# A change to a kernel

A Trainium2 kernel in raw Bass. Each change is traced through the code before it is run; then its result is given, and at the end why.

## The inputs

From the reference program:

~~~python
D_MODEL = 1024
BATCH = 1
SEQ = 256
DEPTH = 4
N_MIXERS = 3
HEAD_DIM = 64
PLE_DIM = 256
D_FF = 4 * D_MODEL
NORM_EPS = 1e-6
NEG_INF = -1e30
Q_BLOCK = 128
REL_BUCKETS = 32
REL_MAX_DIST = 128
REL_HEADS = D_MODEL // HEAD_DIM
DA_HEADS = D_MODEL // (2 * HEAD_DIM)
DA_IN = 3 * D_MODEL
NSA_HEADS = D_MODEL // HEAD_DIM
NSA_KV_GROUPS = 4
NSA_GROUP_SIZE = NSA_HEADS // NSA_KV_GROUPS
NSA_CMP_LEN = 32
NSA_CMP_STRIDE = 16
NSA_CMP_HIDDEN = 256
NSA_SEL_LEN = 64
NSA_TOP_N = 16
NSA_WINDOW = 512
NSA_Q_CHUNK = 64
NSA_FORCE_SCORE = 1e4
NSA_KV_DIM = NSA_KV_GROUPS * HEAD_DIM
NSA_IN = NSA_HEADS * HEAD_DIM + 6 * NSA_KV_DIM + 3 * NSA_HEADS
FOX_HEADS = D_MODEL // HEAD_DIM
FOX_IN = 3 * D_MODEL + FOX_HEADS
N_DA = (DEPTH + 2) // 3
N_NSA = (DEPTH + 1) // 3
N_FOX = DEPTH // 3
DEPTH_2 = 2
D_FF_2 = 2816
SSD_EXPAND = 2
SSD_D_INNER = SSD_EXPAND * D_MODEL
SSD_HEAD_DIM = 64
SSD_HEADS = SSD_D_INNER // SSD_HEAD_DIM
SSD_GROUPS = 4
SSD_HPG = SSD_HEADS // SSD_GROUPS
def setup_inputs(seed=0):
    out = dict(first_inputs(seed))
    for name, value in second_inputs(seed + 1).items():
        if name != "x":
            out[name + "_2"] = value
    return out
def setup_inputs(seed=0):
    import zlib
    import numpy as np
    out = dict(_drawn_inputs(seed))
    spreads = {}
    factors = {'da_subln': 2.905,
     'ln_ffn1_2': 8.0,
     'ln_mix_2': 7.162,
     'conv_b_2': 30.361,
     'd_skip_2': 28.112,
     'ssd_norm_2': 39.371,
     'q_lora_norm_2': 8.0,
     'kv_lora_norm_2': 8.0,
     'q_norm_2': 8.0,
     'k_norm_2': 8.0,
     'ln_ffn2_2': 8.0}
    for name, (base, spread) in spreads.items():
        noise = np.random.default_rng([zlib.crc32(name.encode()), seed]).standard_normal(out[name].shape)
        drawn = base * np.exp(spread * noise) if base else spread * noise
        out[name] = __import__('jax').numpy.asarray(drawn.astype(out[name].dtype))
    for name, factor in factors.items():
        out[name] = (out[name] * factor).astype(out[name].dtype)
    return out
~~~

## The kernel

This version passes the check below. Parts that the changes do not touch are left out, as marked.

~~~python
import math
from contextlib import ExitStack, contextmanager
import numpy as np
import concourse.bass as bass
from concourse import mybir
from concourse.alu_op_type import AluOpType as ALU
F32 = mybir.dt.float32
F32R = mybir.dt.float32r
I32 = mybir.dt.int32
ACT = mybir.ActivationFunctionType
AX = mybir.AxisListType
P = 128
D = 1024
S = 256
NT = S // P
DC = D // P
DEPTH = 4
NEG = -1.0e30
EPS = 1e-6
NS = 4
BLK = 2048
H64 = 16
NB = 32
NCMP = (S - 32) // 16 + 1
# ... lines 25 to 32 left out
        self.eng, self.n, self.per, self.i, self.last = eng, {}, {}, None, None
        self.m = 0
    def adds(self, s, k=1):
        self.n[s] = self.n.get(s, 0) + k
        self.last = s
        return k
    def skip(self, s, k=1):
        self.n[s] = self.n.get(s, 0) + k
    def sofar(self, s, back=0):
        v = self.n.get(s, 0) - back
        if self.i is not None and self.per.get(s, 0):
            return self.i * self.per[s] + v
        return v
    def next(self, s, k=1):
        self.skip(s, k)
        return self.sofar(s)
    def seen(self, s, back=0):
        if self.n.get(s, 0) - back <= 0 and self.i is not None:
            raise ValueError(f"{s.name}: the first turn would wait for nothing")
        return self.n.get(s, 0) - back > 0
    @contextmanager
    def loop(self, turns, per):
        start = dict(self.n)
        with self.eng.Fori(0, turns) as i:
            self.i, self.per = i, per
            yield i
        got = {s: v - start.get(s, 0) for s, v in self.n.items() if v != start.get(s, 0)}
        if got != {s: v for s, v in per.items() if v}:
            raise ValueError(f"a turn adds { {s.name: v for s, v in got.items()} }, stated { {s.name: v for s, v in per.items()} }")
        for s, v in per.items():
            self.n[s] = start.get(s, 0) + turns * v
        self.i, self.per = None, {}
# ... lines 65 to 81 left out
    mask = np.concatenate([np.zeros((P, P), np.float32), tri], axis=1)
# ... lines 83 to 97 left out
def build(nc, d, out, stop=None):
    ctx = ExitStack()
    with ctx:
        sb = lambda n, s, dt=F32: ctx.enter_context(nc.sbuf_tensor(n, s, dt))
        sem = lambda n: ctx.enter_context(nc.semaphore(n))
# ... lines 103 to 106 left out
        yT = sb("yT", [P, DC, S])
        ah = sb("ah", [P, DC, S], F32R)
        al = sb("al", [P, DC, S], F32R)
        ar = sb("ar", [P, 14336])
        ar_r = sb("ar_r", [P, 4096], F32R)
        ident = sb("ident", [P, P])
        ones = sb("ones", [P, P])
        cinv = sb("cinv", [P, 32])
        mask = sb("mask", [P, S])
# ... lines 116 to 122 stand in the diff
        s_raw = [sem(f"s_raw{n}") for n in range(NS)]
        s_hi = sem("s_hi")
        s_lo = sem("s_lo")
        s_mm = sem("s_mm")
# ... lines 127 to 133 left out
        s_ev = sem("s_ev")
        s_evd = sem("s_evd")
        s_a = sem("s_a")
        s_d = sem("s_d")
# ... lines 138 to 157 left out
        s_ptl = sem("s_ptl")
# ... lines 159 to 165 stand in the diff
        s_e = sem("s_e")
        s_pt = sem("s_pt")
        s_pc = sem("s_pc")
        s_o = sem("s_o")
        s_od = sem("s_od")
# ... lines 171 to 176 left out
        s_wo = sem("s_wo")
# ... lines 178 to 180 left out
        s_mix = sem("s_mix")
        s_mixp = sem("s_mixp")
        s_mixa = sem("s_mixa")
        scratch = nc.dram_tensor("bias_rows", [H64, 512], F32, kind="Internal").ap()
        bias_kept = nc.dram_tensor("bias_kept", [P, H64 * S], F32, kind="Internal").ap()
        def view(t, at, shape):
            n = math.prod(shape[1:])
            v = t[:, at:at + n]
            if len(shape) == 2:
                return v
            names = "abcd"[:len(shape) - 1]
            return v.rearrange(f"p ({' '.join(names)}) -> p {' '.join(names)}", **{c: s for c, s in zip(names[1:], shape[2:])})
# ... lines 193 to 202 stand in the diff
        hh = view(ar_r, 0, [P, 4, 2, S])
# ... lines 204 to 211 left out
        bank = lambda b: ps[:, b, :].rearrange("p (g t) -> p g t", g=2)
# ... lines 213 to 231 left out
        def sp_wide(E, w, cols, kc=DC):
# ... lines 233 to 286 left out
        def pe_T(E, xa, xb, b0, s, cols=S, kc=DC, k0=0, first=True, final=True, width=S, between=None):
# ... lines 288 to 300 left out
        def pe_pair(E, b0, s, after=None, xa=ah, xb=al, first=True, final=True):
# ... lines 302 to 314 left out
        def pe_rows(E, xa, xb, out, s, cols=512, kcs=(4, 4)):
# ... lines 316 to 332 left out
        def pe_sums(E, pair, pairs, b, at=0):
# ... lines 334 to 350 left out
        epsc = sm[:, 612:613]
# ... lines 352 to 357 left out
        def act_normed(E, nch, b, oh, mid=0, hi=0):
# ... lines 359 to 366 left out
        def dve_normed(E, src, gcol, nch, b, oh, ol, mid=0, lo=0):
# ... lines 368 to 382 left out
        def act_scaled(E, gcol, squares=True, his=()):
# ... lines 384 to 440 left out
        def pe_down(E, u, n, s, after=None):
# ... lines 442 to 560 left out
            def square(j):
                if normed:
                    E.eng.wait_ge(s_x, E.next(s_x, 2))
                    act_square(E, j, xT[:, 2 * j:2 * j + 2, :])
# ... lines 565 to 575 left out
        def dve_ple(E, gcol=None):
# ... lines 577 to 663 left out
        def dve_added(E, scale, gcol=None, los=(0, 0, 0, 1), s=s_x):
            for b in range(4):
                x = xT[:, 2 * b:2 * b + 2, :]
                E.eng.wait_ge(s_md, E.next(s_md))
                nc.vector.scalar_tensor_tensor(out=x, in0=bank(4 + b), scalar=scale, in1=x, op0=ALU.mult, op1=ALU.add).then_inc(s, E.adds(s, 2))
                if gcol is not None and b:
                    dve_scaled(E, gcol, 2 * b - 2)
                    dve_scaled(E, gcol, 2 * b - 1)
                if gcol is not None and b == 3:
                    dve_scaled(E, gcol, DC - 2)
                    dve_scaled(E, gcol, DC - 1)
                for _ in range(los[b]):
# ... lines 676 to 823 stand in the diff
                E.eng.wait_ge(s_tp, E.next(s_tp))
                for c in (2 * b, 2 * b + 1):
                    sc = scale(c) if callable(scale) else scale
                    last = nc.scalar.activation(oh[:, c, :], bank(b)[:, c % 2, :], ACT.Copy, scale=sc)
                last.then_inc(s_uh, E.adds(s_uh))
        def dve_turn(E, scale=1.0, oh=None, ol=None):
            oh, ol = (ah, al) if oh is None else (oh, ol)
# ... lines 831 to 952 left out
        def sp_qkv(E, w, between=None):
# ... lines 954 to 969 left out
        def act_qkv(E):
            for j in range(8):
                act_copy(E, [qk[:, 2 * (j % 4):2 * (j % 4) + 2, j // 4, :]], j % 4)
            for h in range(2):
                act_hi(E)
                for q in range(NT):
                    E.eng.wait_ge(s_mm, E.next(s_mm))
                    nc.scalar.activation(vv[:, q, 512 * h:512 * h + 512], ps[:, 4 + 2 * h + q, :], ACT.Copy).then_inc(s_ev, E.adds(s_ev))
                act_hi(E)
        def dve_qkv(E):
# ... lines 980 to 1002 stand in the diff
            E.eng.dma_start(prow[:, :, :], d["p"][layer, 0].rearrange("(q p) n -> p q n", p=P)).then_inc(s_p, 16)
            sp_cols(E, d["ple_w"][layer], D, 2)
            sp_strips(E, d["ple_gate_w"][layer])
        onesw = ones[:, 0:1].to_broadcast([P, S])
# ... lines 1007 to 1022 left out
        def pe_fox(E):
            ev = E.n.get(s_ev, 0)
            pe_qkv(E)
            E.eng.wait_ge(s_ev, ev + 5)
            pe_narrow(E, 16, 8, ah, al, 0, s_mm)
# ... lines 1028 to 1035 stand in the diff
            nc.scalar.activation(fx[0:H64, :], ps[0:H64, 0, 0:S], ACT.Identity, bias=bfc[0:H64, :]).then_inc(s_ev, E.adds(s_ev))
            act_hi(E)
            E.eng.wait_ge(s_mix, E.next(s_mix))
            nc.scalar.activation(fn[0:H64, :], fn[0:H64, :], ACT.Exp).then_inc(s_a, E.adds(s_a))
            E.eng.wait_ge(E.last, E.sofar(E.last))
            nc.scalar.activation(fn[0:H64, :], fn[0:H64, :], ACT.Ln, bias=1.0).then_inc(s_mixa, E.adds(s_mixa))
            act_attention(E, 8)
            act_turn(E)
        def dve_fox(E):
# ... lines 1045 to 1049 left out
            E.eng.wait_ge(s_mixa, E.next(s_mixa))
# ... lines 1051 to 1056 left out
            nc.vector.tensor_scalar(fc[h, :], fc[h, :], -8.0, None, ALU.mult).then_inc(s_d, E.adds(s_d))
            E.eng.wait_ge(E.last, E.sofar(E.last))
# ... lines 1059 to 1065 stand in the diff
            E.eng.dma_start(bias.rearrange("p h k -> p (h k)"), bias_kept).then_inc(s_rows, 16)
        qn = lambda c: qk[:, c, 0, :]
        vsel = view(ar, 4096, [P, NT, DC, 64])
        vwin = view(ar, 5120, [P, NT, DC, 64])
        kwin = view(ar, 13056, [P, 4, S])
        kk = [view(ar, 10240, [P, 4, 16, 16]), view(ar, 11264, [P, 4, 16, 16])]
        yf = yT[:, :, :].rearrange("p c t -> p (c t)")
# ... lines 1073 to 1077 left out
        pc = view(ar, 11264, [P, 32, 32])
# ... lines 1079 to 1081 left out
        def sp_nsa(E):
# ... lines 1083 to 1088 left out
            for h in range(2):
                v = wv(raw, E.m % NS, 512, 4)
                src = w[512 * h:512 * h + 512, :].rearrange("(k p) n -> p k n", p=P)
# ... lines 1092 to 1096 left out
        def pe_nsa(E):
# ... lines 1098 to 1127 left out
            for q in range(NT):
                for h in range(H64):
                    lo, a = slice(64 * (h % 2), 64 * (h % 2) + 64), (q * 8 + h // 2) * 16
# ... lines 1131 to 1134 left out
            for q in range(NT):
# ... lines 1136 to 1140 left out
                for g in range(4):
                    last = nc.tensor.transpose(ps[:, 5, g * P:(g + 1) * P], pc[:, q * 16 + 4 * g:q * 16 + 4 * g + 4, :].rearrange("p h n -> p (h n)"), ident[:, :])
                last.then_inc(s_mixp, E.adds(s_mixp))
                E.eng.wait_ge(s_mixa, E.next(s_mixa))
                for g in range(4):
# ... lines 1146 to 1154 stand in the diff
            for v in range(2):
                E.eng.wait_ge(s_mm, E.next(s_mm))
                dst = kk[v].rearrange("p g a b -> p g (a b)")
                for g in range(4):
                    src = ps[64 * (g % 2):64 * (g % 2) + 64, 4 + v, S * (g // 2):S * (g // 2) + S]
                    nc.scalar.activation(dst[0:64, g, :], src, ACT.Copy)
# ... lines 1161 to 1163 left out
            for v in range(2):
                E.eng.wait_ge(s_mm, E.next(s_mm))
                for g in range(4):
                    src = ps[64 * (g % 2):64 * (g % 2) + 64, 6 + v, S * (g // 2):S * (g // 2) + S]
# ... lines 1168 to 1197 left out
            nc.scalar.activation(ge, gz, ACT.Exp, scale=-2.0 * math.sqrt(2.0 / math.pi)).then_inc(s_mixa, E.adds(s_mixa))
# ... lines 1199 to 1204 left out
            last.then_inc(s_mixa, E.adds(s_mixa))
            E.skip(s_mixp)
            E.eng.wait_ge(s_mix, E.next(s_mix))
            nc.scalar.activation(pc[:, :, 0:NCMP], pc[:, :, 0:NCMP], ACT.Exp).then_inc(s_mixa, E.adds(s_mixa))
            E.skip(s_mix)
            for q in range(NT):
                E.eng.wait_ge(s_mixp, E.next(s_mixp))
# ... lines 1212 to 1219 stand in the diff
                dve_lo(E)
            nc.vector.tensor_scalar(gates[:, :, :], gates[:, :, :], 1.0, None, ALU.add).then_inc(s_d, E.adds(s_d))
            E.eng.wait_ge(E.last, E.sofar(E.last))
            nc.vector.reciprocal(gates[:, :, :], gates[:, :, :]).then_inc(s_d, E.adds(s_d))
            for v in range(2):
                for a in range(16):
                    src = kk[v][:, :, a // 8:a // 8 + NCMP, 2 * (a % 8)].rearrange("p g n -> p n g")
# ... lines 1227 to 1265 left out
            nc.vector.tensor_reduce(csm[:, :], p15, AX.X, ALU.add).then_inc(s_d, E.adds(s_d))
            E.eng.wait_ge(E.last, E.sofar(E.last))
            nc.vector.reciprocal(csm[:, :], csm[:, :]).then_inc(s_d, E.adds(s_d))
# ... lines 1269 to 1271 left out
            for q in range(NT):
                last = nc.vector.tensor_tensor(pc[:, 16 * q:16 * q + 16, 0:NCMP], pc[:, 16 * q:16 * q + 16, 0:NCMP],
                                               cmaskv[:, q, 0:NCMP].unsqueeze(1).to_broadcast([P, 16, NCMP]), ALU.mult)
            last.then_inc(s_d, E.adds(s_d))
            E.eng.wait_ge(E.last, E.sofar(E.last))
            nc.vector.tensor_tensor(p15, p15, csm[:, :].unsqueeze(2).to_broadcast([P, 32, NCMP]), ALU.mult).then_inc(s_mix, E.adds(s_mix))
            for q in range(NT):
                E.skip(s_mixa)
# ... lines 1280 to 1292 stand in the diff
        cin = view(ar, 6144, [P, 2, 2, 260])
# ... lines 1294 to 1355 left out
        def pe_ssd(E):
# ... lines 1357 to 1387 left out
            for g in range(4):
# ... lines 1389 to 1398 left out
                for q in range(NT):
# ... lines 1400 to 1402 left out
                    if q == 0:
                        last.then_inc(s_o, E.adds(s_o))
                        nc.tensor.matmul(ps[:, 1, :], brow2[:, g, :], xdw.rearrange("p h n -> p (h n)"), start=True, stop=True).then_inc(s_mixp, E.adds(s_mixp))
                    else:
                        E.eng.wait_ge(s_pc, E.next(s_pc))
                        nc.tensor.matmul(ps[:, 1, :], bct[:, 1, g, P:S], stt[:, :], start=True, stop=True).then_inc(s_o, E.adds(s_o))
# ... lines 1409 to 1415 left out
            E.skip(s_mix, 2)
# ... lines 1417 to 1427 stand in the diff
        xrows = lambda h: xs[:, :, 2 * h:2 * h + 2, :].rearrange("p q a n -> p q (a n)")
        def act_ssd(E):
            E.eng.wait_ge(s_tp, E.next(s_tp))
            nc.scalar.activation(cw[:, :], ps[:, 6, 0:120], ACT.Copy, scale=0.5).then_inc(s_mixa, E.adds(s_mixa))
            E.eng.wait_ge(s_mixa, E.sofar(s_mixa))
            for i in range(13):
                if i < 12:
                    src = bank(i % 4)
# ... lines 1436 to 1623 left out
        vm = view(ar, 0, [P, NT, 4, 2, P])
        qkn = view(ar, 2048, [P, 8, 2, S])
        qkr = view(ar, 6144, [P, 4, 2, S])
        rows = view(ar, 10240, [P, NT, 8, 192])
        cqT = view(ar, 4096, [P, 4, S])
# ... lines 1629 to 1636 stand in the diff
        invf = yf[:, 1536:1568]
# ... lines 1638 to 1643 left out
        def pe_to_T(E):
            E.eng.wait_ge(s_mix, E.next(s_mix))
            for b in range(4):
# ... lines 1647 to 1649 left out
                last.then_inc(s_tp, E.adds(s_tp))
            for b in range(2):
# ... lines 1652 to 1655 left out
                last.then_inc(s_tp, E.adds(s_tp))
            E.skip(s_ev, 6)
        def act_to_T(E, a):
            for b in range(4):
                E.eng.wait_ge(s_tp, E.next(s_tp))
                nc.scalar.activation(qkn[:, 2 * b:2 * b + 2, a, :], bank(b), ACT.Copy).then_inc(s_ev, E.adds(s_ev))
# ... lines 1662 to 1682 stand in the diff
            pe_T(E, ah, al, 2, s_mm)
# ... lines 1684 to 1716 left out
            E.skip(s_mix)
# ... lines 1718 to 1725 stand in the diff
            for b in range(4):
# ... lines 1727 to 1732 left out
        def act_mla(E, gcol):
            E.eng.wait_ge(s_mm, E.next(s_mm))
            nc.scalar.activation(sq[:, 4:6, :], bank(2), ACT.Square).then_inc(s_sq, E.adds(s_sq))
# ... lines 1736 to 1750 left out
            for b in range(2):
                for q in range(NT):
                    for n in range(2):
                        E.eng.wait_ge(s_mm, E.next(s_mm))
                        src = ps[:, 4 * b + 2 * q + n, :].rearrange("p (h a n) -> p h a n", h=2, a=2)
                        j = 2 * b + n
                        nc.scalar.activation(rows[:, q, 2 * j:2 * j + 2, 0:P], src[:, :, 0, :], ACT.Copy)
                        nc.scalar.activation(vm[:, q, j], src[:, :, 1, :], ACT.Copy).then_inc(s_ev, E.adds(s_ev))
                act_hi(E)
            E.eng.wait_ge(s_mix, E.next(s_mix))
            nc.scalar.activation(trig[:, :, :, :], trig[:, :, :, :], ACT.Sin).then_inc(s_mixa, E.adds(s_mixa))
            for a in (1, 0):
                E.eng.wait_ge(s_mix, E.next(s_mix))
                nc.scalar.activation(s16[:, :], s16[:, :], ACT.Sqrt).then_inc(s_mixa, E.adds(s_mixa))
                E.skip(s_mix)
                act_to_T(E, a)
                if a == 1:
                    for b in range(3):
                        for q in range(NT):
                            E.eng.wait_ge(s_mm, E.next(s_mm))
                            nc.scalar.activation(rows.rearrange("p q h n -> p q (h n)")[:, q, 512 * b:512 * b + 512], ps[:, 2 * b + q, :], ACT.Copy).then_inc(s_ev, E.adds(s_ev))
                        act_hi(E)
            E.eng.wait_ge(s_ev, E.sofar(s_ev))
            nc.scalar.activation(sm[:, 600:601], sm[:, 0:1], ACT.Copy).then_inc(s_wo, E.adds(s_wo))
            act_attention(E, 4)
            act_turn(E, 1.0, bh)
            for _ in range(4):
                act_hi(E)
# ... lines 1779 to 1838 left out
        def dve_mla(E, gcol):
# ... lines 1840 to 1849 left out
            for q in range(NT):
                last = nc.vector.tensor_copy(rows[:, q, :, P:192], krr[:, q, :].unsqueeze(1).to_broadcast([P, 8, 64]))
# ... lines 1852 to 1854 left out
            for b in range(3):
# ... lines 1856 to 1862 stand in the diff
            def low(c):
# ... lines 1864 to 1931 left out
        def _(eng):
# ... lines 1933 to 1946 left out
        def _(eng):
# ... lines 1948 to 1951 left out
        def _(eng):
            E = Track(eng)
            pe_start(E)
            for layer in range(DEPTH):
                if layer % 3 == 0:
# ... lines 1957 to 1966 stand in the diff
                    pe_fox(E)
# ... lines 1968 to 1976 left out
        def _(eng):
# ... lines 1978 to 1981 left out
            for layer in range(DEPTH):
                if layer:
                    act_normed(E, DC, 0, ah, hi=1)
                if layer % 3 == 0:
# ... lines 1986 to 1992 stand in the diff
                    act_nsa(E)
# ... lines 1994 to 2007 left out
        def _(eng):
# ... lines 2009 to 2012 left out
            for layer in range(DEPTH):
                if layer:
                    dve_normed(E, xT, g1(layer, 0), DC, 3, ah, al, lo=1)
                if layer % 3 == 0:
                    lamL[0] = layer // 3
                    dve_qkv(E)
                    if layer == 0:
                        dve_lam_end(E)
                        E.skip(s_rows, 16)
# ... lines 2022 to 2028 stand in the diff
# ... lines 2029 to 2058 left out
~~~

## The check

Each version is built for the chip and then run in the instruction-level simulator with its race detector on. The run must end, and the outputs must be finite and agree with the reference within bounds. A version can fail by a data race, a semaphore race, a deadlock, NaN or inf, wrong values, a read of memory that it has not written, or a refusal by the build. The simulator fills memory that was never written with NaN and refuses most reads of bytes that still belong to an earlier tile. The race detector takes semaphore waits and drains, with what follows from them, as order. Queue order serves between TensorE's matmuls and transposes, except in the row-tile case below; on another engine it does not order a compute instruction's write after an earlier compute instruction's read, whatever the distance. It also counts as data races, when nothing orders them, two engines on one PSUM bank and 32-partition quadrant, reads included; two matmuls from different row tiles of one tiling mode into one bank and quadrant; and two Pool instructions in which different Q7 cores both read or both write the same 16 partitions, the cores being counted from each operand's start partition. A wait on an engine's compute instruction covers its earlier compute instructions. Most reads of SBUF or PSUM bytes last written under another tensor's name are refused, padding included.

## Change 1, to the kernel above

~~~diff
--- before.py
+++ after.py
@@ -116,7 +116,7 @@
         gT = sb("gT", [P, P])
         g2 = sb("g2", [P, P])
         st = sb("st", [P, S])
-        sm = sb("sm", [P, 616])
+        sm = sb("sm", [P, 652])
         ps = ctx.enter_context(nc.psum_tensor("ps", [P, 8, 512], F32))
         s_const = sem("s_const")
         s_rows = sem("s_rows")
@@ -159,7 +159,7 @@
         s_sg = sem("s_sg")
         s_x = sem("s_x")
         s_tp = sem("s_tp")
-        s_stg = sem("s_stg")
+        s_hn = sem("s_hn")
         s_sc = sem("s_sc")
         s_scd = sem("s_scd")
         s_mx = sem("s_mx")
@@ -193,10 +193,9 @@
         qk = view(ar, 0, [P, DC, 2, S])
         vv = view(ar, 4096, [P, NT, D])
         bias = view(ar, 6144, [P, H64, S])
-        scb = view(ar, 10240, [P, 2, 384])
-        eb = view(ar, 11008, [P, 2, 384])
+        scb = view(ar, 10240, [P, 2, 2, 384])
         ptb = view(ar, 11776, [P, 2, 384])
-        stg = view(ar, 12544, [P, 2, S])
+        otmp = view(ar, 12544, [P, 2, 2, P])
         fcm = view(ar, 6144, [P, H64, S])
         orow = yT[:, :, :].rearrange("p c t -> p (c t)").rearrange("p (q n) -> p q n", q=NT)
         rr = view(ar, 13312, [P, 2, 2, S])
@@ -676,148 +675,157 @@
                     dve_lo(E)
         v4 = vv.rearrange("p q (j n) -> p q j n", n=P)
         o4 = orow.rearrange("p q (j n) -> p q j n", n=P)
-        nm, sums, rs = view(sm, 0, [P, 2, 2]), view(sm, 4, [P, 2, 2]), view(sm, 8, [P, 2, 2])
+        nm, sums, rs = view(sm, 616, [P, 2, 2, 2]), view(sm, 624, [P, 3, 2, 2]), view(sm, 636, [P, 2, 2, 2])
         lamn = view(sm, 12, [P, 2])
         lamL = [0]
         gates = view(sm, 16, [P, NT, 48])
         g6 = gates.rearrange("p q (j c b) -> p q j c b", c=2, b=3)
         COLS = ((0, P), (P, 384))
-        def pe_scores(E, fox=None):
-            E.eng.wait_ge(s_stg, E.next(s_stg))
-            if E.seen(s_scd):
-                E.eng.wait_ge(s_scd, E.sofar(s_scd))
-            for c in range(2):
-                lo = slice(64 * c, 64 * c + 64)
-                for q, (a, b) in enumerate(COLS):
-                    o, keys = ps[:, c, a:b], slice(0, b - a)
-                    if fox is not None:
-                        nc.tensor.matmul(o, ones[:, :], fcm[:, 2 * fox + c, keys], start=True, stop=False)
-                    last = nc.tensor.matmul(o, stg[lo, 0, q * P:(q + 1) * P], stg[lo, 1, keys], start=fox is None, stop=True)
-                last.then_inc(s_sc, E.adds(s_sc))
-            E.skip(s_scd, 2)
-        def pe_values(E, j, shared, wide=64, v=None):
-            E.eng.wait_ge(s_e, E.next(s_e))
-            for c in range(2):
-                for n in range(3):
-                    last = nc.tensor.transpose(ps[:, 2 + c, n * P:(n + 1) * P], eb[:, c, n * P:(n + 1) * P], ident[:, :])
-                last.then_inc(s_pt, E.adds(s_pt))
-            if E.seen(s_od):
-                E.eng.wait_ge(s_od, E.sofar(s_od))
-            for c in range(2):
-                E.eng.wait_ge(s_pc, E.next(s_pc))
-                if v is not None:
-                    val = lambda t: v(t, j, c)
-                elif wide == P:
-                    val = lambda t: vv[:, t, :].rearrange("p (h n) -> p h n", n=P)[:, 2 * j + c, :]
-                else:
-                    val = lambda t: v4[:, t, j, :] if shared else v4[:, t, j, 64 * c:64 * c + 64]
-                w = P if shared else wide
-                nc.tensor.matmul(ps[:, 4 + c, 0:w], ptb[:, c, 0:P], val(0), start=True, stop=True)
-                nc.tensor.matmul(ps[:, 4 + c, P:P + w], ptb[:, c, P:2 * P], val(0), start=True, stop=False)
-                last = nc.tensor.matmul(ps[:, 4 + c, P:P + w], ptb[:, c, 2 * P:], val(1), start=False, stop=True)
-                last.then_inc(s_o, E.adds(s_o))
-            E.skip(s_od, 2)
-        def act_exp(E):
-            E.eng.wait_ge(s_mx, E.next(s_mx))
-            for c in range(2):
-                for q, (a, b) in enumerate(COLS):
-                    last = nc.scalar.activation(eb[:, c, a:b], scb[:, c, a:b], ACT.Exp, bias=nm[:, c, q:q + 1], accum_out=sums[:, c, q:q + 1])
-            last.then_inc(s_e, E.adds(s_e))
-        def act_pt(E):
-            if E.seen(s_o):
-                E.eng.wait_ge(s_o, E.sofar(s_o))
-            for c in range(2):
+        def pe_attention(E, n, score, value, wide, last=None):
+            scd, e, pc, od = (E.n.get(s, 0) for s in (s_scd, s_e, s_pc, s_od))
+            def scores(j):
+                if j >= 2:
+                    E.eng.wait_ge(s_scd, scd + j - 1)
+                for c in range(2):
+                    for q, (a, b) in enumerate(COLS):
+                        mm = score(j, c, slice(q * P, (q + 1) * P), slice(0, b - a), ps[:, 2 * (j % 2) + c, a:b])
+                mm.then_inc(s_sc, E.adds(s_sc))
+            def turn(j):
+                E.eng.wait_ge(s_e, e + j + 1)
+                for c in range(2):
+                    for t in range(3):
+                        mm = nc.tensor.transpose(ps[:, 4 + c, t * P:(t + 1) * P], scb[:, j % 2, c, t * P:(t + 1) * P], ident[:, :])
+                mm.then_inc(s_pt, E.adds(s_pt))
+            def values(j):
+                E.eng.wait_ge(s_pc, pc + j + 1)
+                if j >= 2:
+                    E.eng.wait_ge(s_od, od + j - 1)
+                for c in range(2):
+                    o = ps[:, 6 + j % 2, c * S:(c + 1) * S]
+                    nc.tensor.matmul(o[:, 0:wide], ptb[:, c, 0:P], value(j, c, 0), start=True, stop=True)
+                    nc.tensor.matmul(o[:, P:P + wide], ptb[:, c, P:2 * P], value(j, c, 0), start=True, stop=False)
+                    mm = nc.tensor.matmul(o[:, P:P + wide], ptb[:, c, 2 * P:], value(j, c, 1), start=False, stop=True)
+                mm.then_inc(s_o, E.adds(s_o))
+            scores(0)
+            scores(1)
+            for j in range(n):
+                turn(j)
+                if j + 2 < n:
+                    scores(j + 2)
+                elif j + 1 == n and last is not None:
+                    last(od)
+                values(j)
+            for s in (s_scd, s_e, s_pc, s_od):
+                E.skip(s, n)
+        def act_attention(E, n, squares=False):
+            def exps(j):
+                E.eng.wait_ge(s_mx, E.next(s_mx))
+                for c in range(2):
+                    for q, (a, b) in enumerate(COLS):
+                        x = scb[:, j % 2, c, a:b]
+                        act = nc.scalar.activation(x, x, ACT.Exp, bias=nm[:, j % 2, c, q:q + 1], accum_out=sums[:, j % 3, c, q:q + 1])
+                act.then_inc(s_e, E.adds(s_e))
+            def probs():
                 E.eng.wait_ge(s_pt, E.next(s_pt))
-                nc.scalar.activation(ptb[:, c, :], ps[:, 2 + c, 0:384], ACT.Copy).then_inc(s_pc, E.adds(s_pc))
-            E.skip(s_o, 2)
-        def dve_stage(E, j, src=None):
-            nc.vector.tensor_copy(stg[:, :, :], (qk if src is None else src)[:, j, :, :]).then_inc(s_stg, E.adds(s_stg))
-        def dve_scale(E, j, table, scale):
-            for c in range(2):
+                nc.scalar.activation(ptb[:, :, :], ps[:, 4:6, 0:384], ACT.Copy).then_inc(s_pc, E.adds(s_pc))
+            def square(j):
+                E.eng.wait_ge(s_od, E.next(s_od))
+                if E.seen(s_hn, 4):
+                    E.eng.wait_ge(s_hn, E.sofar(s_hn, 4))
+                for q in range(NT):
+                    act = nc.scalar.activation(osq[:, j % 5, q, :], o4[:, q, j, :], ACT.Square, accum_out=hs[:, 8 * q + j:8 * q + j + 1])
+                act.then_inc(s_hn, E.adds(s_hn))
+            exps(0)
+            for j in range(n):
+                if j + 1 < n:
+                    exps(j + 1)
+                probs()
+                if squares and j:
+                    square(j - 1)
+            if squares:
+                square(n - 1)
+            else:
+                E.skip(s_od, n)
+        def dve_attention(E, n, kind, scale, table, wide=64):
+            def scaled(j):
                 E.eng.wait_ge(s_sc, E.next(s_sc))
                 for a, b in COLS:
-                    tab = bias[:, 2 * j + c, :] if table else mask[:, :]
-                    tab = tab[:, S - (b - a):]
-                    last = nc.vector.scalar_tensor_tensor(out=scb[:, c, a:b], in0=ps[:, c, a:b], scalar=scale, in1=tab, op0=ALU.mult, op1=ALU.add)
-                last.then_inc(s_scd, E.adds(s_scd))
-            E.eng.wait_ge(s_scd, E.sofar(s_scd))
-            for q, (a, b) in enumerate(COLS):
-                last = nc.vector.tensor_reduce(nm[:, :, q], scb[:, :, a:b], AX.X, ALU.max, negate=True)
-            last.then_inc(s_mx, E.adds(s_mx))
-        def dve_sums(E, j, kind, branch=0):
-            E.eng.wait_ge(s_e, E.next(s_e))
-            E.eng.wait_ge(E.last, E.sofar(E.last))
-            nc.vector.reciprocal(rs[:, :, :], sums[:, :, :]).then_inc(s_d, E.adds(s_d))
-            E.eng.wait_ge(s_d, E.sofar(s_d))
-            if kind == "da":
-                nc.vector.tensor_scalar(rs[:, 1, :], rs[:, 1, :], lamn[:, lamL[0]:lamL[0] + 1], None, ALU.mult).then_inc(s_d, E.adds(s_d))
+                    w = b - a
+                    tab = bias[:, 2 * (j % 8):2 * (j % 8) + 2, S - w:] if table else mask[:, S - w:].unsqueeze(1).to_broadcast([P, 2, w])
+                    op = nc.vector.scalar_tensor_tensor(out=scb[:, j % 2, :, a:b], in0=ps[:, 2 * (j % 2):2 * (j % 2) + 2, a:b], scalar=scale, in1=tab,
+                                                        op0=ALU.mult, op1=ALU.add)
+                op.then_inc(s_scd, E.adds(s_scd))
+                E.eng.wait_ge(s_scd, E.sofar(s_scd))
+                for q, (a, b) in enumerate(COLS):
+                    op = nc.vector.tensor_reduce(nm[:, j % 2, :, q], scb[:, j % 2, :, a:b], AX.X, ALU.max, negate=True)
+                op.then_inc(s_mx, E.adds(s_mx))
+            def out(j):
+                r = rs[:, j % 2]
+                E.eng.wait_ge(s_e, E.next(s_e))
+                nc.vector.reciprocal(r, sums[:, j % 3]).then_inc(s_d, E.adds(s_d))
                 E.eng.wait_ge(s_d, E.sofar(s_d))
-            if kind == "nsa":
-                nc.vector.tensor_tensor(rs[:, :, :], rs[:, :, :], g6[:, :, j, :, branch].rearrange("p q c -> p c q"), ALU.mult).then_inc(s_d, E.adds(s_d))
-                E.eng.wait_ge(s_d, E.sofar(s_d))
-        def dve_out(E, j, kind, add=False, wide=64):
-            for c in range(2):
+                if kind == "da":
+                    nc.vector.tensor_scalar(r[:, 1, :], r[:, 1, :], lamn[:, lamL[0]:lamL[0] + 1], None, ALU.mult).then_inc(s_d, E.adds(s_d))
+                    E.eng.wait_ge(s_d, E.sofar(s_d))
+                if kind == "nsa":
+                    nc.vector.tensor_tensor(r, r, g6[:, :, j % 8, :, 1 + j // 8].rearrange("p q c -> p c q"), ALU.mult).then_inc(s_d, E.adds(s_d))
+                    E.eng.wait_ge(s_d, E.sofar(s_d))
                 E.eng.wait_ge(s_o, E.next(s_o))
-                for q in range(NT):
-                    w = P if kind == "da" else wide
-                    if kind == "da":
-                        o = o4[:, q, j, :]
-                    elif wide == P:
-                        o = orow[:, q, :].rearrange("p (h n) -> p h n", n=P)[:, 2 * j + c, :]
-                    else:
-                        o = o4[:, q, j, 64 * c:64 * c + 64]
-                    src = ps[:, 4 + c, q * P:q * P + w]
-                    if add or (kind == "da" and c):
-                        last = nc.vector.scalar_tensor_tensor(out=o, in0=src, scalar=rs[:, c, q:q + 1], in1=o, op0=ALU.mult, op1=ALU.add)
-                    else:
-                        last = nc.vector.tensor_scalar(o, src, rs[:, c, q:q + 1], None, ALU.mult)
-                last.then_inc(s_od, E.adds(s_od))
-                if kind == "da" and c == 0:
-                    E.eng.wait_ge(s_od, E.sofar(s_od))
-        def pe_attention(E, n, shared=False, fox=False, wide=64, scores=pe_scores, v=None):
-            f = (lambda j: j) if fox else (lambda j: None)
-            scores(E, f(0))
-            scores(E, f(1))
-            pe_values(E, 0, shared, wide, v)
-            with E.loop(n - 2, {s_stg: 1, s_scd: 2, s_sc: 2, s_e: 1, s_pt: 2, s_pc: 2, s_o: 2, s_od: 2}) as i:
-                scores(E, f(i + 2))
-                pe_values(E, i + 1, shared, wide, v)
-            pe_values(E, n - 1, shared, wide, v)
-        def act_attention(E, n):
-            act_exp(E)
-            act_pt(E)
-            with E.loop(n - 1, {s_mx: 1, s_e: 1, s_pt: 2, s_pc: 2, s_o: 2}):
-                act_exp(E)
-                act_pt(E)
-        def dve_attention(E, n, kind, scale, branch=0, src=None, table=True, wide=64, stage=dve_stage):
-            add = branch > 0
-            stage(E, 0, src)
-            dve_scale(E, 0, table, scale)
-            stage(E, 1, src)
-            dve_sums(E, 0, kind, branch)
-            per = {s_sc: 2, s_scd: 2, s_mx: 1, s_stg: 1, s_o: 2, s_od: 2, s_e: 1, s_d: 1 + (kind in ("da", "nsa"))}
-            with E.loop(n - 2, per) as i:
-                dve_scale(E, i + 1, table, scale)
-                stage(E, i + 2, src)
-                dve_out(E, i, kind, add, wide)
-                dve_sums(E, i + 1, kind, branch)
-            dve_scale(E, n - 1, table, scale)
-            dve_out(E, n - 2, kind, add, wide)
-            dve_sums(E, n - 1, kind, branch)
-            dve_out(E, n - 1, kind, add, wide)
-        def pe_turn(E, src=None, ready=None):
-            src = orow if src is None else src
-            if ready is None:
-                E.eng.wait_ge(s_mix, E.next(s_mix))
-            else:
-                if E.seen(ready):
+                src = ps[:, 6 + j % 2, :].rearrange("p (c q n) -> p c q n", c=2, q=NT)[:, :, :, 0:wide]
+                rb = r.unsqueeze(3).to_broadcast([P, 2, NT, wide])
+                if wide == P:
+                    dst = orow.rearrange("p q (j c n) -> p c q j n", c=2, n=P)[:, :, :, j % 4, :]
+                else:
+                    dst = orow.rearrange("p q (j c n) -> p c q j n", c=2, n=64)[:, :, :, j % 8, :]
+                if kind == "da":
+                    nc.vector.tensor_tensor(otmp[:, :, :, :], src, rb, ALU.mult).then_inc(s_d, E.adds(s_d))
+                    E.eng.wait_ge(s_d, E.sofar(s_d))
+                    nc.vector.tensor_tensor(o4[:, :, j, :], otmp[:, 0], otmp[:, 1], ALU.add).then_inc(s_od, E.adds(s_od))
+                elif kind == "nsa":
+                    t = otmp[:, :, :, 0:wide]
+                    nc.vector.tensor_tensor(t, src, rb, ALU.mult).then_inc(s_d, E.adds(s_d))
+                    E.eng.wait_ge(s_d, E.sofar(s_d))
+                    nc.vector.tensor_tensor(dst, dst, t, ALU.add).then_inc(s_od, E.adds(s_od))
+                else:
+                    nc.vector.tensor_tensor(dst, src, rb, ALU.mult).then_inc(s_od, E.adds(s_od))
+            scaled(0)
+            scaled(1)
+            for j in range(n):
+                if j + 2 < n:
+                    scaled(j + 2)
+                out(j)
+        def pe_scores_heads(keys_of, fox=False):
+            def score(j, c, qs, keys, o):
+                lo = slice(64 * c, 64 * c + 64)
+                if fox:
+                    nc.tensor.matmul(o, ones[:, :], fcm[:, 2 * j + c, keys], start=True, stop=False)
+                return nc.tensor.matmul(o, qk[lo, j % 8, 0, qs], keys_of(j)[lo, keys], start=not fox, stop=True)
+            return score
+        def pe_turn_bank(E, b, src):
+            for c in (2 * b, 2 * b + 1):
+                for q in range(NT):
+                    o = ps[:, b, (c % 2) * S + q * P:(c % 2) * S + (q + 1) * P]
+                    last = nc.tensor.transpose(o, src[:, q, c * P:(c + 1) * P], ident[:, :])
+            last.then_inc(s_tp, E.adds(s_tp))
+        def pe_turn(E, src, ready, step=0):
+            for b in range(4):
+                if step:
+                    E.eng.wait_ge(ready, E.next(ready, step))
+                elif b == 0:
                     E.eng.wait_ge(ready, E.sofar(ready))
-            for b in range(4):
-                for c in (2 * b, 2 * b + 1):
-                    for q in range(NT):
-                        o = ps[:, b, (c % 2) * S + q * P:(c % 2) * S + (q + 1) * P]
-                        last = nc.tensor.transpose(o, src[:, q, c * P:(c + 1) * P], ident[:, :])
-                last.then_inc(s_tp, E.adds(s_tp))
+                pe_turn_bank(E, b, src)
+        def pe_turn_half(n):
+            def early(E):
+                def last(od):
+                    E.eng.wait_ge(s_od, od + n - 2)
+                    for b in range(2):
+                        pe_turn_bank(E, b, orow)
+                return last
+            def late(E):
+                E.eng.wait_ge(s_od, E.sofar(s_od))
+                for b in range(2, 4):
+                    pe_turn_bank(E, b, orow)
+            return early, late
         def act_turn(E, scale=1.0, oh=None):
             oh = ah if oh is None else oh
             for b in range(4):
@@ -980,23 +988,23 @@
             for _ in range(12):
                 dve_lo(E)
         hs = view(sm, 128, [P, 16])
-        osq = view(ar, 0, [P, 2048])
+        osq = view(ar, 13056, [P, 5, NT, P])
+        def pe_da(E):
+            pe_attention(E, 8, pe_scores_heads(lambda j: qk[:, j, 1, :]), lambda j, c, t: v4[:, t, j, :], P)
+            E.skip(s_mixa)
+            pe_turn(E, orow, s_mix, 1)
+        def act_subln(E):
+            E.eng.wait_ge(s_hn, E.sofar(s_hn))
+            nc.scalar.activation(hs[:, :], hs[:, :], ACT.Sqrt, scale=1.0 / P, bias=epsc).then_inc(s_mixa, E.adds(s_mixa))
+            E.skip(s_mix, 4)
         def dve_subln(E):
-            of = orow.rearrange("p q (h n) -> p (q h) n", n=P)
-            E.eng.wait_ge(s_od, E.sofar(s_od))
-            nc.vector.tensor_tensor(osq[:, :], yT[:, :, :].rearrange("p c t -> p (c t)"), yT[:, :, :].rearrange("p c t -> p (c t)"), ALU.mult).then_inc(s_d, E.adds(s_d))
-            E.eng.wait_ge(E.last, E.sofar(E.last))
-            nc.vector.tensor_reduce(hs[:, :], osq.rearrange("p (h n) -> p h n", n=P), AX.X, ALU.add).then_inc(s_d, E.adds(s_d))
-            E.eng.wait_ge(E.last, E.sofar(E.last))
-            nc.vector.tensor_scalar(hs[:, :], hs[:, :], 1.0 / P, EPS, ALU.mult, ALU.add).then_inc(s_mix, E.adds(s_mix))
             E.eng.wait_ge(s_mixa, E.next(s_mixa))
             nc.vector.reciprocal(hs[:, :], hs[:, :]).then_inc(s_d, E.adds(s_d))
-            E.eng.wait_ge(E.last, E.sofar(E.last))
-            nc.vector.tensor_tensor(of, of, hs[:, :].unsqueeze(2).to_broadcast([P, 16, P]), ALU.mult).then_inc(s_mix, E.adds(s_mix))
-        def act_subln(E):
-            E.eng.wait_ge(s_mix, E.next(s_mix))
-            nc.scalar.activation(hs[:, :], hs[:, :], ACT.Sqrt).then_inc(s_mixa, E.adds(s_mixa))
-            E.skip(s_mix)
+            E.eng.wait_ge(s_d, E.sofar(s_d))
+            h3 = hs.rearrange("p (q j) -> p q j", q=NT)
+            for b in range(4):
+                o, r = o4[:, :, 2 * b:2 * b + 2, :], h3[:, :, 2 * b:2 * b + 2]
+                nc.vector.tensor_tensor(o, o, r.unsqueeze(3).to_broadcast([P, NT, 2, P]), ALU.mult).then_inc(s_mix, E.adds(s_mix))
         def sp_rest(E, layer):
             sp_mlp(E, d["mlp_w1"][layer], d["mlp_w2"][layer])
             E.eng.wait_ge(s_x, 24 * layer + 8)
@@ -1028,8 +1036,9 @@
             E.skip(s_ev)
             E.skip(s_mix)
             E.skip(s_mixa)
-            pe_attention(E, 8, fox=True)
-            pe_turn(E, ready=s_od)
+            early, late = pe_turn_half(8)
+            pe_attention(E, 8, pe_scores_heads(lambda j: qk[:, j, 1, :], True), lambda j, c, t: v4[:, t, j, 64 * c:64 * c + 64], 64, early(E))
+            late(E)
         def act_fox(E):
             act_qkv(E)
             E.eng.wait_ge(s_mm, E.next(s_mm))
@@ -1059,7 +1068,7 @@
             E.eng.wait_ge(s_scr, E.next(s_scr, 32))
             nc.vector.tensor_tensor(fcm[:, :, :], fc[:, :].unsqueeze(1).to_broadcast([P, H64, S]),
                                            ident[:, 0:H64].unsqueeze(2).to_broadcast([P, H64, S]), ALU.mult).then_inc(s_d, E.adds(s_d))
-            dve_attention(E, 8, "fox", 0.125, table=False)
+            dve_attention(E, 8, "fox", 0.125, False)
             dve_turn(E)
         def pool_bias_again(E):
             E.eng.wait_ge(s_x, 24 * 2 + 8)
@@ -1146,9 +1155,10 @@
                     last = nc.tensor.matmul(ps[:, 6 + g // 2, (g % 2) * S:(g % 2) * S + S], pcT[:, g, :], vbd[:, g, :, :].rearrange("p h n -> p (h n)"), start=True, stop=True)
                 last.then_inc(s_mixp, E.adds(s_mixp))
             E.skip(s_mix)
-            for v in (vsel, vwin):
-                pe_attention(E, 8, v=lambda t, j, c: v[:, t, j, :])
-            pe_turn(E, ready=s_od)
+            early, late = pe_turn_half(16)
+            pe_attention(E, 16, pe_scores_heads(lambda j: qk[:, j, 1, :] if j < 8 else kwin[:, (j - 8) // 2, :]),
+                         lambda j, c, t: (vsel if j < 8 else vwin)[:, t, j % 8, :], 64, early(E))
+            late(E)
         def act_nsa(E):
             for j in range(4):
                 act_copy(E, [qk[:, 2 * j:2 * j + 2, 0, :]], j)
@@ -1212,8 +1222,7 @@
                 nc.scalar.activation(pcT[:, :, :], ps[:, 5, :].rearrange("p (g n) -> p g n", g=4), ACT.Copy).then_inc(s_mixa, E.adds(s_mixa))
                 E.skip(s_mixp)
                 E.skip(s_mix)
-            for branch in range(2):
-                act_attention(E, 8)
+            act_attention(E, 16)
             act_turn(E)
         def dve_nsa(E):
             for _ in range(11):
@@ -1280,13 +1289,7 @@
                 E.skip(s_mixp)
                 E.eng.wait_ge(s_mixp, E.next(s_mixp))
                 nc.vector.tensor_copy(orow[:, q, :].rearrange("p (b n) -> p b n", b=2), ps[:, 6:8, :]).then_inc(s_mix, E.adds(s_mix))
-            dve_attention(E, 8, "nsa", 0.125, branch=1)
-            E.eng.wait_ge(E.last, E.sofar(E.last))
-            for r in range(2):
-                last = nc.vector.tensor_copy(qk.rearrange("p (g r) a t -> p g r a t", r=2)[:, :, r, 1, :], kwin[:, :, :])
-            last.then_inc(s_d, E.adds(s_d))
-            E.eng.wait_ge(E.last, E.sofar(E.last))
-            dve_attention(E, 8, "nsa", 0.125, branch=2)
+            dve_attention(E, 16, "nsa", 0.125, True)
             dve_turn(E)
         xs = view(ar, 0, [P, NT, 4, 512])
         bct = view(ar, 4096, [P, 2, 4, S])
@@ -1417,11 +1420,11 @@
             E.eng.wait_ge(s_mix, E.next(s_mix))
             for h in range(2):
                 if h == 0:
-                    pe_turn(E, xrows(0), ready=s_mix)
+                    pe_turn(E, xrows(0), s_mix)
                 pe_pair(E, 4, s_wd if h == 0 else s_md, xa=bh, xb=bl, first=h == 0, final=h == 1)
                 pe_T(E, bh, bl, 6, s_wd if h == 0 else s_md, first=h == 0, final=h == 1)
                 if h == 0:
-                    pe_turn(E, xrows(1), ready=s_mix)
+                    pe_turn(E, xrows(1), s_mix)
                 pe_T(E, bh, bl, 7, s_wd if h == 0 else s_md, first=h == 0, final=h == 1)
             for b in range(4):
                 pe_T(E, ah, al, b, s_mm)
@@ -1629,8 +1632,6 @@
         ckT = view(ar, 5120, [P, 2, S])
         krr = view(ar, 13312, [P, NT, 64])
         rb = view(ar, 13312, [P, NT, 8, 64])
-        sgn = view(ar, 12544, [P, 2, 2, S])
-        sgr = view(ar, 13568, [P, 2, S])
         yq = yf[:, 0:1536].rearrange("p (h n) -> p h n", n=192)
         rt1 = yf[:, 0:512].rearrange("p (q h n) -> p q h n", q=NT, h=8)
         rt2 = yf[:, 512:1024].rearrange("p (q h n) -> p q h n", q=NT, h=8)
@@ -1662,21 +1663,10 @@
             for b in range(2):
                 E.eng.wait_ge(s_tp, E.next(s_tp))
                 nc.scalar.activation(qkr[:, 2 * b:2 * b + 2, a, :], bank(4 + b), ACT.Copy).then_inc(s_ev, E.adds(s_ev))
-        def pe_scores_mla(E, _):
-            E.eng.wait_ge(s_stg, E.next(s_stg))
-            if E.seen(s_scd):
-                E.eng.wait_ge(s_scd, E.sofar(s_scd))
-            for c in range(2):
-                lo = slice(64 * c, 64 * c + 64)
-                for q, (a, b) in enumerate(COLS):
-                    o, keys, qs = ps[:, c, a:b], slice(0, b - a), slice(q * P, (q + 1) * P)
-                    nc.tensor.matmul(o, sgn[:, c, 0, qs], sgn[:, c, 1, keys], start=True, stop=False)
-                    last = nc.tensor.matmul(o, sgr[lo, 0, qs], sgr[lo, 1, keys], start=False, stop=True)
-                last.then_inc(s_sc, E.adds(s_sc))
-            E.skip(s_scd, 2)
-        def dve_stage_mla(E, j, _):
-            nc.vector.tensor_copy(sgn.rearrange("p c a t -> p (c a t)"), qkn.rearrange("p (j c) a t -> p j (c a t)", c=2)[:, j, :])
-            nc.vector.tensor_copy(sgr[:, :, :], qkr[:, j, :, :]).then_inc(s_stg, E.adds(s_stg))
+        def score_mla(j, c, qs, keys, o):
+            h, lo = 2 * j + c, slice(64 * c, 64 * c + 64)
+            nc.tensor.matmul(o, qkn[:, h, 0, qs], qkn[:, h, 1, keys], start=True, stop=False)
+            return nc.tensor.matmul(o, qkr[lo, j, 0, qs], qkr[lo, j, 1, keys], start=False, stop=True)
         def pe_mla(E):
             E.skip(s_sg, 4)
             E.eng.wait_ge(s_sg, E.sofar(s_sg, 1))
@@ -1718,8 +1708,9 @@
             E.eng.wait_ge(s_ev, E.sofar(s_ev))
             pe_to_T(E)
             E.eng.wait_ge(s_ev, E.sofar(s_ev))
-            pe_attention(E, 4, wide=P, scores=pe_scores_mla, v=lambda t, j, c: vm[:, t, j, c, :])
-            pe_turn(E, ready=s_od)
+            early, late = pe_turn_half(4)
+            pe_attention(E, 4, score_mla, lambda j, c, t: vm[:, t, j, c, :], P, early(E))
+            late(E)
             pe_pair(E, 4, s_md, xa=bh, xb=bl)
             pe_T(E, bh, bl, 6, s_md)
             pe_T(E, bh, bl, 7, s_md)
@@ -1856,7 +1847,7 @@
                 dve_lo(E)
             dve_heads(E, qng)
             E.eng.wait_ge(s_wo, E.next(s_wo))
-            dve_attention(E, 4, "mla", 192.0 ** -0.5, table=False, wide=P, stage=dve_stage_mla)
+            dve_attention(E, 4, "mla", 192.0 ** -0.5, False, P)
             dve_turn(E, 1.0, bh, bl)
             for _ in range(4):
                 dve_lo(E)
@@ -1957,10 +1948,7 @@
                     pe_qkv(E)
                     if layer == 0:
                         pe_flip(E)
-                    pe_attention(E, 8, shared=True)
-                    E.skip(s_mix)
-                    E.skip(s_mixa)
-                    pe_turn(E)
+                    pe_da(E)
                 elif layer == 1:
                     pe_nsa(E)
                 else:
@@ -1986,7 +1974,7 @@
                     act_qkv(E)
                     if layer == 0:
                         act_flip(E)
-                    act_attention(E, 8)
+                    act_attention(E, 8, True)
                     act_subln(E)
                     act_turn(E, lambda c: subl[:, layer // 3:layer // 3 + 1])
                 elif layer == 1:
@@ -2022,7 +2010,7 @@
                         E.eng.wait_ge(s_mixa, E.next(s_mixa))
                     else:
                         E.eng.wait_ge(s_rows, E.next(s_rows, 16))
-                    dve_attention(E, 8, "da", 0.125)
+                    dve_attention(E, 8, "da", 0.125, True, P)
                     dve_subln(E)
                     dve_turn(E, lambda c: subl[:, layer // 3:layer // 3 + 1])
                 elif layer == 1:
~~~

### Trace

1. The diff by hunk, in order.
- `sm` grows from 616 to 652 columns (144 bytes).
- `s_stg` goes and `s_hn` comes.
- `scb` becomes ar 10240..11776. `eb` and `stg` are gone. `otmp` is ar 12544..13056.
- `nm`, `sums`, `rs` move to sm 616, 624, 636.
- The attention is rewritten. Scores use banks 0..3, transposes banks 4 and 5, values banks 6 and 7. Semaphores between the engines are `s_sc`, `s_scd`, `s_mx`, `s_e`, `s_pt`, `s_pc`, `s_o`, `s_od`.
- `pe_turn` takes `ready` and `step`, and `pe_turn_half` starts two banks early.
- `osq` is ar 13056..14336, and subln uses squares made on ScalarE.
- Fox, NSA, SSD and MLA callers change, as do the three engines' main bodies.

2. Space and extents. `scb` is 2*2*384 = 1536, ending at 11776 where `ptb` begins. `ptb` ends at 12544, `otmp` at 13056, and `osq` with 5*2*128 = 1280 ends at exactly 14336. `kwin` is 13056..14080, clear of `otmp`. `nm` ends at 624, `sums` at 636, `rs` at 644, below 652. Nothing here overlaps within attention.

3. Steady-state scores. `scores(2)` waits `scd + 1`, which is `scaled(0)` done, and rewrites banks 0 and 1. `scores(7)` waits `scd + 6`, which is `scaled(5)` done, and rewrites banks 2 and 3. DVE increments `s_scd` once per trip, so the numbers agree.

4. Is `scb[j%2]` rewritten too soon? `scaled(j+2)` waits for `s_sc` of `scores(j+2)`. PE issues that after `turn(j)`, and its matmuls complete in program order, so the transposes of `scb[j%2]` have finished. ScalarE's in-place exp came before through `s_e`. The wait in `scaled` is the closing line.

5. `turn(j)` rewrites banks 4 and 5, which `probs(j-1)` reads. Between them `values(j-1)` waited `pc + j`. `ptb` is rewritten by `probs(j)` after `s_pt` of `turn(j)`, which PE issues behind `values(j-1)`. `values(2)` into bank 6 waits `od + 1`, that is `out(0)`. All three are ordered.

6. Small DVE state. `sums[j%3]` is rewritten by `exps(j+3)` after `s_mx` of `scaled(j+3)`, which follows `out(j)` on DVE, and the wait in `scaled` on its own `s_scd` covers `out(j)`. `rs[1]` at j=7 follows `out(6)`, whose `s_d` wait covers `out(5)`. `otmp` is rewritten only behind a wait on the new reciprocal's `s_d`, which covers the previous add.

7. Liveness for n=8: PE issues scores 0 and 1, DVE scales both, ScalarE does exps 0 and 1, PE turns 0, scores 2, then values 0 after `s_pc`. DVE does `scaled(2)`, `out(0)`. ScalarE does `exps(2)`, which needs only `scaled(2)`, then `probs(1)`, then `square(0)`. The tail trips lack only the look-ahead. No cycle shows.

8. Early turn. For n=8 the wait is `od + 6`, so j=0..5 are out, and banks 0 and 1 transpose chunks 0..3. For n=16 it is `od + 14`, so j=8..11 are done. For n=4 it is `od + 2`, and pairs 0 and 1 are chunks 0..3. Bank 0's last scores (j=n-2) were read by `scaled(n-2)`, earlier than `out(n-3)`. Sound in every case.

9. Subln counts. DVE increments `s_mix` four times, PE takes four by `E.next(ready, step)` with step 1, and ScalarE skips four. `s_mixa` is one on each. `s_hn` waits four back, with five `osq` slots. Balanced.

10. Operands. DVE has at most one PSUM input in each changed instruction. The `dst` views have three free dims. ScalarE reading `ps[:, 4:6, 0:384]` covers two banks. Nothing suggests a refusal.

11. Now the removed waits. The old `pe_scores` began with `E.eng.wait_ge(s_stg, E.next(s_stg))`, and DVE incremented `s_stg` after copying `qk`, behind everything DVE did before attention. The new `scores(j)` waits only `if j >= 2`. What orders `scores(0)` and `scores(1)` after their inputs and after the banks' earlier readers?

12. Fox shows every line of its PE part outside its callees: `pe_qkv(E)`, `wait_ge(s_ev, ev + 5)`, `pe_narrow(E, 16, 8, ah, al, 0, s_mm)`, three `E.skip` calls, `pe_turn_half(8)`, `pe_attention(...)`. `E.skip` only counts and emits no wait. `pe_turn_half` and `early(E)` emit nothing at that point. So `scores(0)` follows `pe_narrow` with no wait in between.

13. Bank 0: `pe_narrow` fills it and signals `s_mm`. ScalarE then runs `activation(fx[0:H64, :], ps[0:H64, 0, 0:S], ACT.Identity, ...)`. PE's next instruction is a matmul into `ps[:, 0, 0:128]` with `start=True`. The ScalarE read cannot come before `pe_narrow` ends, and no wait inside `pe_narrow` can cover a read that needs `pe_narrow`'s own result. Engines are independent, so the write and the read in bank 0, partitions 0..63, are unordered.

14. The same matmul reads `fcm[:, 0, keys]`. DVE writes `fcm` only after `s_mix` and `s_mixa` traffic that starts from that ScalarE read, and a wait on `s_scr`, and signals it on `s_d`. PE has no wait on `s_d`, nor on anything later in that chain. That is a second unordered pair, over ar 6144 and up. Those bytes belong to the same tensor `ar` and held bias rows before, so a race fits better than an unwritten read.

15. DA and the others. Layer 3 goes from `pe_qkv` straight into `pe_da`. There `qk` is read after ScalarE copies whose last waits, if any, are in left-out lines; the fox line `ev + 5` suggests `pe_qkv` itself stops short. Layer 0 has `pe_flip` in between, also left out. NSA's `scores(0)` follows a `s_mixa` wait for `pcT`, which covers ScalarE's earlier copies. MLA waits `E.eng.wait_ge(s_ev, E.sofar(s_ev))` just before attention. The SSD `pe_turn` keeps its wait on `s_mix`.

16. Weighing. The steady pipeline, counts and space hold. The start of fox attention lost its only gate and leaves two certain unordered pairs, bank 0 against ScalarE and `fcm` against DVE. Layer 3, perhaps layer 0, may share the gap. Wrong values could follow, but the race detector should report first. The forecast is a data race.

Verdict before the run: it fails with a data race (chance of passing: 4 in 100).

### Result

The version failed with a data race.

~~~text
PsumBankConflict: PSUM bank conflict (core 0): Activation READ(ps) and the earlier PE WRITE(ps) both use PSUM bank 0, partitions 0-31, and nothing orders them: the earlier instruction is PE instruction #6296 and engine Activation is only synchronized with PE instructions through #6295.
Prior Instruction I-8210 :  PE Matmult out=[dt.float32@ps_set:[[4096, 128], [1, 128]]] in=[dt.float32@ar_set+6144:[[14336, 128], [1, 128]], dt.float32@ones_set:[[128, 128], [1, 128]]] start_tensor_calc=True stop_tensor_calc=False tile_size=(128, 128) tile_position=(0, 0) 
Current Instruction I-26758 : ACT Activation wait:S[s_mm]>=63 out=[dt.float32@ar_set+10240:[[14336, 16], [1, 256]]] in=[dt.float32@ps_set:[[4096, 16], [1, 256]], dt.float32@sm_set+126:[[652, 16], [1, 1]], 1, 0] func=ActivationFunctionType.Identity  update:S[s_ev]++1
~~~

## Trying a fix

Step 13 found this: matmul #6296, reading `ones` and `fcm` (`ar`+6144), is the ungated `scores(0)`; the `fx` Activation's `s_mm` wait covers PE only through #6295. A DVE signal before `scaled(0)` restores the start gate for every caller, covering step 14's `fcm` pair too.

~~~diff
--- before.py
+++ after.py
@@ -161,4 +161,5 @@
         s_tp = sem("s_tp")
         s_hn = sem("s_hn")
+        s_stg = sem("s_stg")
         s_sc = sem("s_sc")
         s_scd = sem("s_scd")
@@ -707,4 +708,5 @@
                     mm = nc.tensor.matmul(o[:, P:P + wide], ptb[:, c, 2 * P:], value(j, c, 1), start=False, stop=True)
                 mm.then_inc(s_o, E.adds(s_o))
+            E.eng.wait_ge(s_stg, E.next(s_stg))
             scores(0)
             scores(1)
@@ -789,4 +791,5 @@
                 else:
                     nc.vector.tensor_tensor(dst, src, rb, ALU.mult).then_inc(s_od, E.adds(s_od))
+            nc.vector.memset(sm[:, 644:645], 0.0).then_inc(s_stg, E.adds(s_stg))
             scaled(0)
             scaled(1)
@@ -1763,5 +1766,5 @@
                         act_hi(E)
             E.eng.wait_ge(s_ev, E.sofar(s_ev))
-            nc.scalar.activation(sm[:, 600:601], sm[:, 0:1], ACT.Copy).then_inc(s_wo, E.adds(s_wo))
+            nc.scalar.activation(sm[:, 600:601], epsc, ACT.Copy).then_inc(s_wo, E.adds(s_wo))
             act_attention(E, 4)
             act_turn(E, 1.0, bh)
~~~

The `memset` follows DVE's `s_mixa` wait and `fcm` write, so its signal orders both pairs before `scores(0)`; each attention adds and waits one `s_stg`. Column 644 is free. Since `nm` left column 0, MLA's `s_wo` copy may read unwritten bytes there, so it takes `epsc`. The risks are one more semaphore, left-out readers of banks 2 and 3 at the DA start, and a hidden fault in the rewritten pipeline. Chance of passing: 77 in 100.

The patched version passed the check.

The run confirms that the `s_stg` gate, with the other hunks, passes the check; it was not run on a chip. It does not show that the `epsc` hunk was needed. The patch makes the missing order in fox, and it orders more than that fault needs: the gate stands before every attention, while the printed lines of NSA and MLA already have a wait before their first scores. A gate in `pe_fox` alone, on a signal from the `fcm` write, would be narrower. Whether the DA start needs the gate too rests on left-out lines.

## Why change 1 failed

The deciding rule is the check's: two engines on one PSUM bank and quadrant need an order, reads included. Before the change, PE's wait on DVE's staging copy gave it, since DVE staged only after its own `s_mixa` wait.

The fault could show on a chip: the Trainium skill's PSUM page says that two engines on one bank and quadrant at the same time raise `PSUM_COLLISION` (status 1004), and that the colliding read mostly gets wrong data. An early matmul could also use stale `fcm`.

The trace in hindsight. The forecast was right. Steps 11 to 13 decided it.

Step 13 is false in its "partitions 0..63": `H64 = 16`, so the read covers partitions 0 to 15, inside the reported quadrant 0-31. The conclusion stands.

Step 14's second fault, `fcm` read with no wait on DVE, is not in the message; it follows from the printed lines, and the patched version closes it with the same gate. Step 15's doubt about DA rested on left-out lines. No run settles it for layer 3, since the patched version gates every caller.

The trace missed one more thing. `act_mla` in the failing version reads `sm[:, 0:1]`, the column that `nm` filled before change 1 moved it to 616. No printed line shows a write to that column afterwards, though some views whose definitions are left out may lie over it, so steps 2 and 10 passed too quickly over a possible read of unwritten memory. No run settles that either; the patched version reads `epsc` there.

To carry over. When a pipeline rewrite removes a staging copy and its semaphore, list what that wait also ordered for the first trips: the new operands' writers and the last readers of each PSUM bank the loop starts on. Count-only calls such as `E.skip` give no order.
